# A change to a kernel

A Trainium2 kernel in raw Bass. Each change is traced through the code before it is run; then its result is given, and at the end why.

## The inputs

From the reference program:

~~~python
D_MODEL = 1024
BATCH = 1
SEQ = 512
DEPTH = 1
MEM_LEN = 256
CONV_W = 512
CONV_WIDTH = 3
ATT_HEADS = 8
ATT_DH = 64
ATT_W = ATT_HEADS * ATT_DH
MOBA_BLOCK = 256
MOBA_TOPK = 3
Q_CHUNK = 16
MEM_HEADS = 4
MEM_DH = 128
MEM_W = MEM_HEADS * MEM_DH
NUM_BUCKETS = 32
MAX_EXACT = NUM_BUCKETS // 2
MAX_DISTANCE = 1024
D_FF = 2816
FFN_CONV_WIDTH = 3
N_BRANCHES = 3
RMS_EPS = 1e-6
NEG = -1e30
IN_SPLITS = [CONV_W, CONV_W, CONV_W, ATT_W, ATT_W, ATT_W, MEM_W, D_MODEL, D_MODEL, D_MODEL]
IN_COLS = sum(IN_SPLITS)
IN_OFFSETS = list(np.cumsum(IN_SPLITS)[:-1])
HG_HEADS = 4
HG_DK = 128
HG_DV = 128
HG_WIDTH = HG_HEADS * HG_DV
SA_HEADS = 4
SA_DH = 64
SA_WIDTH = SA_HEADS * SA_DH
MEM_DH_2 = 64
MEM_WIDTH = MEM_HEADS * MEM_DH_2
MIX_WIDTH = HG_WIDTH + SA_WIDTH + MEM_WIDTH
IDX_HEADS = 8
IDX_DH = 64
TOPK_MAX = 256
N_MEM = 256
D_FF_2 = -(-8 * D_MODEL // (3 * 256)) * 256
CHUNK = 64
Q_BLOCK = 128
EPS = 1e-6
IN_WIDTH = sum(IN_SIZES)
f32 = jnp.float32
def setup_inputs(seed=0):
    out = dict(first_inputs(seed))
    for name, value in second_inputs(seed + 1).items():
        if name != "x":
            out[name + "_2"] = value
    return out
def setup_inputs(seed=0):
    import zlib
    import numpy as np
    out = dict(_drawn_inputs(seed))
    spreads = {}
    factors = {'g_mem': 7.573,
     'b_gate': 8.0,
     'ffn_conv_b': 5.857,
     'norm_mix_2': 6.531,
     'norm_mem_2': 41.967,
     'norm_ffn_2': 16.492,
     'hg_out_gain_2': 21.643,
     'sa_q_gain_2': 141.559,
     'sa_k_gain_2': 97.483,
     'mem_q_gain_2': 37.76,
     'mem_k_gain_2': 46.289}
    for name, (base, spread) in spreads.items():
        noise = np.random.default_rng([zlib.crc32(name.encode()), seed]).standard_normal(out[name].shape)
        drawn = base * np.exp(spread * noise) if base else spread * noise
        out[name] = __import__('jax').numpy.asarray(drawn.astype(out[name].dtype))
    for name, factor in factors.items():
        out[name] = (out[name] * factor).astype(out[name].dtype)
    return out
~~~

## The kernel

This version passes the check below. Parts that the changes do not touch are left out, as marked.

~~~python
import math
from contextlib import ExitStack
import numpy as np
import concourse.bass as bass
from concourse import mybir
F32 = mybir.dt.float32
F32R = mybir.dt.float32r
U8 = mybir.dt.uint8
ACT = mybir.ActivationFunctionType
ALU = mybir.AluOpType
AX = mybir.AxisListType
P = 128
D = 1024
KT = D // P
S = 512
TT = S // P
M = 256
MT = M // P
# ... lines 19 to 22 left out
HEADS, DH = 8, 64
MHEADS, MDH = 4, 128
NB, NB_EXACT, NB_DIST = 32, 16, 1024
HG, HDK = 4, 128
SAH = 4
# ... lines 28 to 53 left out
UNITS = ([("mem", h, i, M) for h in range(MHEADS) for i in range(TT)]
# ... lines 55 to 58 left out
UNIT0 = {"mem": 0, "att": 16, "mem_2": 48, "sa": 64}
IDX = [(i, h) for i in range(1, TT) for h in range(IDXH)]
S_BANKS, S_BANKS_2, T_BANK, O_BANK, R_BANK, TAIL_BANK = (4, 5, 0, 1), (4, 5, 0), 6, 7, 1, 1
MIX_MEM, MIX_HG, MIX_SA = 0, 256, 768
# ... lines 63 to 67 left out
LAG = 3
# ... lines 69 to 102 left out
class Slot:
    def __init__(self, bank, before, ready, load, per=0, ready_per=0):
        self.bank, self.before, self.ready, self.load = bank, before, ready, load
        self.per, self.ready_per = per, ready_per
def plan_banks():
    used, told = [0] * 8, [0] * 8
    slot = {}
    def use(key, bank, load=None):
        if load is None:
            told[bank] += 1
        slot[key] = Slot(bank, used[bank], told[bank] if load is None else load + 1, load)
        used[bank] += 1
    def tiles(name, n, banks=(0, 1, 2, 3), first=None, per=1):
        for t in range(n):
            last = first is not None and t % per == per - 1
            use((name, t), banks[t % len(banks)], first + t // per if last else None)
    def together(name, first):
        for t in range(4):
            use((name, t), (4, 5, 2, 3)[t], {1: first, 3: first + 1}.get(t))
    def loop(name, banks, times, ends, loads):
        own = [b for c, b in enumerate(banks) if c not in ends]
        for c, b in enumerate(banks):
            if c in ends:
                slot[name, c] = Slot(b, used[b] + banks[:c].count(b), ends[c] + 1, ends[c], banks.count(b), loads)
            else:
                earlier = [x for e, x in enumerate(banks[:c]) if e not in ends].count(b)
                slot[name, c] = Slot(b, used[b] + banks[:c].count(b), told[b] + earlier + 1, None, banks.count(b),
# ... lines 130 to 134 left out
    def norm(k):
        use(("sum", k), 7)
        use(("spread", k), 7)
    def attention(kind, n):
        for s in range(n):
            w = UNIT0[kind] + s
            if kind == "mem_2":
                use(("S", w), S_BANKS_2[(s // 2 if s < SAH * TT else s + 1) % 3])
# ... lines 143 to 150 stand in the diff
                if kind == "att":
                    use(("R", g), R_BANK)
    tiles("mem_k", 4, first=0, per=2)
    use(("spread", "mem"), 6)
    tiles("mem_v", 4, (4, 5, 7, 6), first=2, per=2)
    tiles("qm", 4, first=FIRST["qm"], per=2)
    use(("spread", "x"), 6)
    tiles("bias", 2, (4, 5))
    attention("mem", MHEADS * TT)
    tiles("v", 8, (2, 3), first=FIRST["v"], per=4)
    use(("q", 0), 0)
    for t in range(1, 4):
        use(("q", t), t, FIRST["q"] + t // 2 if t % 2 else None)
    tiles("k", 4, first=FIRST["k"], per=2)
    attention("att", HEADS * TT)
    tiles("cc", 4, (2, 3), first=FIRST["cc"], per=2)
    tiles("cv", 4, (2, 3), first=FIRST["cv"], per=2)
    tiles("cb", 4, (2, 3), first=FIRST["cb"], per=2)
    loop("branch", [0, 1, 2, 3, 4, 5, 6, 7] * 2, 3,
         {c: FIRST["branch"] + m for m, c in enumerate((1, 3, 7, 9, 11, 15))}, 6)
    tiles("w_out", KT, first=FIRST["w_out"], per=2)
    norm("mix")
    use(("mem_k2", 0), 6, FIRST["mem_k2"])
    together("up_first", FIRST["up"])
    norm("ffn")
    tiles("up_second", 4, first=FIRST["up"] + 2, per=2)
# ... lines 177 to 179 left out
    tiles("mem_v2", 2, first=FIRST["mem_v2"], per=2)
    together("iq", FIRST["iq"])
    norm("x_2")
    use(("ik", 0), 6, FIRST["idx"])
    use(("iw", 0), 1)
    for w in range(len(IDX)):
        use(("idx", w), 4 + w % 4)
    tiles("turn_km", 2, (2, 3))
    tiles("hf", 4, first=FIRST["hf"], per=2)
    tiles("hq", 4, first=FIRST["hq"], per=2)
    for t in range(16):
        use((LEVEL_LOADS[t // 4], t % 4), t % 3, FIRST["sq"] + t // 4 if t % 4 == 3 else None)
    for name in TURNS.values():
        tiles(name, 2, (3,))
    tiles("self", HG, (4, 5, 6, 7))
    for lv in range(LEVELS):
        tiles(("level", lv), 2, (4 + 2 * (lv % 2), 5 + 2 * (lv % 2)))
    attention("mem_2", 2 * SAH * TT)
    tiles("hi", 8, (2, 3), first=FIRST["hi"], per=4)
    tiles("hg", 8, (2, 3), first=FIRST["hg"], per=4)
# ... lines 200 to 206 stand in the diff
    loop("up_2", [0, 1, 2, 3], FT // 2 - 1, {1: FIRST["up_2"] + 2, 3: FIRST["up_2"] + 3}, 2)
    loop("down_2", [0, 1, 2, 3], 2, {1: FIRST["down_2"] + 2, 3: FIRST["down_2"] + 5}, 6)
    return slot
class Chain:
    def __init__(self, engine, sem):
        self.engine, self.sem, self.n, self.add = engine, sem, 0, 0
# ... lines 213 to 222 left out
def build(nc, A, out):
    slot = plan_banks()
    ctx = ExitStack()
    with ctx:
        base = (nc.sbuf_base + 63) // 64 * 64
        K = 1024
        def at(name, offset, shape, dt=F32):
            return nc.alloc_sbuf_tensor_at(name, [P, *shape], dt, offset=base + offset)
# ... lines 231 to 242 left out
        ident = at("ident", small + 2816, [P])
        ones = at("ones", small + 3328, [P])
        st = at("st", small + 3840, [6, 16])
        mx = at("mx", small + 4224, [8, 4])
        q_root = at("q_root", small + 1280, [2, 2, 16])
        sums = at("sums", small + 1536, [2, 2 * TT])
        AR = small + 4352
# ... lines 250 to 290 left out
        mix = at("mix", AR, [TT, D])
        g_tok = [at("g_tok0", AR + 64 * K, [TT, COLS]), at("g_tok1", AR + 26 * K, [TT, COLS])]
        abs_z = at("abs_z", AR + 16 * K, [HG * S])
        km_tok = at("km_tok", AR + 24 * K, [MT, M])
        km_sq = at("km_sq", AR + 18 * K, [MT, M])
        kmT = [at("kmT_even", AR + 26 * K, [2, M]), at("kmT_odd", AR + 24 * K, [2, M])]
        vm = at("vm", AR + 28 * K, [MT, M])
# ... lines 298 to 317 left out
        sfx = at("sfx", AR, [HG * S])
        z = [at(f"z{s}", AR + (32 - 24 * s) * K, [HG * S]) for s in range(2)]
        kT = at("kT", AR + 40 * K, [TT - 1, HG, HDK])
        hg_sq = [at(f"hg_sq{s}", AR + (20 + 2 * s) * K, [S]) for s in range(2)]
        th = [at(f"th{s}", AR + (24 + s) * K, [COLS]) for s in range(2)]
        mo_hi = at("mo_hi", AR + 16 * K, [KT, S], F32R)
        mo_lo = at("mo_lo", AR + 72 * K, [KT, S], F32R)
# ... lines 325 to 330 stand in the diff
        def sem(name):
            return ctx.enter_context(nc.semaphore(name))
        raw_full = [sem(f"raw_full{s}") for s in range(2)]
        hi_ready = sem("hi_ready")
        lo_ready = sem("lo_ready")
        minus_hi = sem("minus_hi")
        lo_added = sem("lo_added")
        w_used = sem("w_used")
        bank_ready = [sem(f"bank_ready{b}") for b in range(8)]
        bank_free = [sem(f"bank_free{b}") for b in range(8)]
# ... lines 341 to 351 left out
        root_ready = sem("root_ready")
        scaled = sem("scaled")
        inv_ready = sem("inv_ready")
        gated = sem("gated")
        conv_done = sem("conv_done")
        rounded = sem("rounded")
        split = sem("split")
# ... lines 359 to 365 stand in the diff
        x_ready = sem("x_ready")
        seed = sem("seed")
        act_gate = sem("act_gate")
        prod = sem("prod")
        a_up = sem("a_up")
        a_down = sem("a_down")
        relu_used = sem("relu_used")
# ... lines 373 to 389 left out
        def turn(key, i=None):
            return slot[key].before if i is None else slot[key].before + slot[key].per * i
        def completion(key, i=None):
            s_ = slot[key]
            value = s_.ready if i is None else s_.ready + s_.ready_per * i
            return (bank_ready[s_.bank] if s_.load is None else w_used), value
        def scores(w):
            unit, _, _, keys = UNITS[w]
            return slice(w % 2 * M, (w % 2 + 1) * M) if unit == "mem_2" else slice(0, keys)
        def values(w, width):
            return slice(w % 2 * width, (w % 2 + 1) * width) if w >= UNIT0["att"] else slice(0, width)
        def B(key):
            return bank[slot[key].bank]
        @block.sync
        def _(sp):
            def load(n):
                sp.dma_start(raw[n % 2][:, :], A["weights"][n, :, :]).then_inc(raw_full[n % 2], 16)
            def stream(first, last, by_dma=0):
# ... lines 408 to 417 left out
                if (last - first) % 2:
                    sp.wait_ge(lo_ready, last - 2 - by_dma)
                    load(last - 1)
            def toeplitz(pair):
                if pair >= 2:
                    sp.wait_ge(neg_max, UNIT0["att"] + 2 * TT * (pair - 1))
# ... lines 424 to 440 left out
            sp.dma_start(ident[:, :], A["ident"]).then_inc(const_in, 16)
# ... lines 442 to 451 left out
            sp.wait_ge(bank_free[slot["bias", 1].bank], turn(("bias", 1)) + 1)
# ... lines 453 to 475 left out
            for j in range(KT):
                sp.wait_ge(bank_free[j % 4], turn(("down_2", j % 4), j // 4) + 1)
# ... lines 478 to 480 left out
        def _(pool):
# ... lines 482 to 485 left out
            last = ("O", "att", HEADS // 2 - 1)
            pool.wait_ge(bank_free[slot[last].bank], turn(last) + 1)
# ... lines 488 to 497 left out
            pool.wait_ge(bank_free[slot["spread", "x_2"].bank], turn(("spread", "x_2")) + 1)
# ... lines 499 to 519 left out
        def _(act):
            link = Chain(act, act_step)
            n = {"sq": 0, "heads": 0, "x": 0}
            def ready(key, i=None):
                act.wait_ge(*completion(key, i))
            def frees(key, ins):
                ins.then_inc(bank_free[slot[key].bank], 1)
            def round_w(m, i=None, per=0):
# ... lines 528 to 536 left out
                nc.scalar.activation(w_hi[PLACE[m]][:, :], raw[m % 2][:, :], ACT.Copy).then_inc(hi_ready, 1)
# ... lines 538 to 553 left out
            def raised(hi, src, gain, j):
                nc.scalar.activation(hi, src, ACT.Copy, scale=vcol(gain, j)).then_inc(rounded, 1)
            def keep_rms(name, dst, tokens=S):
                ready(("spread", name))
                frees(("spread", name), nc.scalar.activation(dst[:, 0:tokens], B(("spread", name))[:, 0:tokens],
                                                             ACT.Copy))
            def tokens_out(name, dst, first=0, count=TT):
                for t in range(first, first + count):
                    ready((name, t))
                    frees((name, t), nc.scalar.activation(dst(t), B((name, t))[:, 0:COLS], ACT.Copy,
                                                          scale=st[:, 5, t % TT:t % TT + 1]))
            def turned(name, tiles, dst, scale=1.0):
                for j in tiles:
                    ready((name, j))
                    nc.scalar.activation(dst(j), B((name, j))[:, :], ACT.Copy, scale=scale).then_inc(rounded, 1)
            def attention_turned(kind, turned_to, depth, out, between):
                group, count = GROUP[kind], UNIT0["att"] - UNIT0["mem"] if kind == "mem" else HEADS * TT
                for s in range(count + LAG):
                    if s >= LAG:
                        w = UNIT0[kind] + s - LAG
                        _, h, i, keys = UNITS[w]
                        ready(("T", w))
                        if (s - LAG) % group == 0 and (s - LAG) // group >= depth:
                            ready(("O", kind, (s - LAG) // group - depth))
                        frees(("T", w), nc.scalar.activation(
                            turned_to(h, i), B(("T", w))[:, 0:keys].rearrange("p (c t) -> p c t", t=P), ACT.Copy))
                    if s < count:
                        w = UNIT0[kind] + s
                        keys = UNITS[w][3]
                        act.wait_ge(neg_max, w + 1)
                        src = row[w % NLP][:, 0:keys]
                        if kind == "mem":
                            src = B(("S", w))[:, 0:keys]
                            if w >= NLP:
                                ready(("T", w - NLP))
                        nc.scalar.activation(row[w % NLP][:, 0:keys], src, ACT.Exp, bias=mx[:, w % 8, 1:2],
                                             scale=MDH ** -0.5 if kind == "mem" else 1.0,
                                             accum_out=mx[:, w % 8, 2:3] if kind == "mem" else
                                             sums[:, s // group % 2, s % group:s % group + 1]).then_inc(exp_ready, 1)
                    if s > group + LAG and (s - LAG - 1) % group == 0:
                        out((s - LAG - 1) // group - 1)
                    between(s)
                out(count // group - 1)
            def attention(kind, count, between=None):
                rb, tb = row_2, pT_2
                for s in range(count + LAG):
                    if s >= LAG:
# ... lines 601 to 610 stand in the diff
                        keys = UNITS[w][3]
                        act.wait_ge(neg_max, w + 1)
                        unit, h, i, _ = UNITS[w]
                        rb = row_m if unit == "mem_2" else row_2
                        src = rb[w % NLP][:, 0:keys]
                        if unit == "mem_2":
                            src = B(("S", w))[:, scores(w)]
# ... lines 618 to 625 stand in the diff
                nc.scalar.activation(dst, src, ACT.Square).then_inc(heads_sq, 1)
            def head_root(width):
                n["heads"] += 1
                root(width, heads_ms, n["heads"])
            def wait_own(key):
                act.wait_ge(bank_free[slot[key].bank], turn(key) + 1)
            act.wait_ge(set_up, 1)
            nc.scalar.activation(st[:, 4, 15:16], ones[:, 0:1], ACT.Sqrt)
            act.wait_ge(vec_in, 16)
            for c in range(3):
                act.wait_ge(lead_in[c], 16)
                piece = slice(PIECES[c], PIECES[c + 1])
                nc.scalar.activation(w_hi[0][:, :].rearrange("p (k c) -> p k c", k=KT)[:, piece, :], lead[:, piece, 1, :],
                                     ACT.Copy).then_inc(hi_ready if c == 2 else hi_piece, 1)
                for j in range(PIECES[c], PIECES[c + 1]):
                    raised(mn_hi[:, j, :], lead[:, j, 0, :], "g_mem", j)
            def token_squares(src, count, first):
                for t in range(count):
                    ins = nc.scalar.activation(src[:, t, :], src[:, t, :], ACT.Square,
                                               accum_out=st[:, 4, first + t:first + t + 1])
                ins.then_inc(tok_sums, 1)
            act.wait_ge(raw_full[1], 16)
            for half_ in range(2):
                cut = slice(half_ * SLOT // 2, (half_ + 1) * SLOT // 2)
                nc.scalar.activation(w_hi[1][:, cut], raw[1][:, cut], ACT.Copy).then_inc(hi_ready if half_ else hi_piece, 1)
            round_w(2)
            act.wait_ge(mem_tok_in, 16)
            token_squares(mem_tok, MT, 8)
            root(MT, mean_ready, 1)
# ... lines 655 to 690 left out
            def mem_out(g):
# ... lines 692 to 694 left out
                nc.scalar.activation(br_hi[:, 8 + g, :], B(("O", "mem", g))[:, :], ACT.Copy).then_inc(rounded, 1)
# ... lines 696 to 705 left out
            for j in range(4):
                wait_own(("O", "att", j))
                nc.scalar.activation(br_hi[:, 4 + j, :], q[:, j, :], ACT.Copy).then_inc(rounded, 1)
            for t in range(4):
                wait_own(("cb", t))
                nc.scalar.activation(br_hi[:, t, :], cy[:, t, :], ACT.Copy).then_inc(rounded, 1)
            def merged_hi(j):
                act.wait_ge(merge_add, 4 + 16 + j + 1)
                nc.scalar.activation(br_hi[:, j, :], merged[:, j, :], ACT.Copy).then_inc(rounded, 1)
            def gates(i, last=False):
                for half in range(2):
                    for m in range(3):
                        round_w(FIRST["branch"] + 3 * half + m + 1, i, 6)
                        for t in range(2 * m, 2 * m + 2) if m < 2 else ():
                            c = 8 * half + t
                            act.wait_ge(bank_free[slot["branch", c].bank], turn(("branch", c), i) + 1)
# ... lines 722 to 763 left out
            def up_turn(name, it, i=None):
                for m in range(2):
# ... lines 766 to 769 left out
                    for c in (2 * m, 2 * m + 1):
                        key = (name, c)
                        act.wait_ge(bank_free[slot[key].bank], turn(key, i) + 1)
# ... lines 773 to 830 left out
            nc.scalar.activation(iwT[64:64 + IDXH, :], B(("ik", 0))[64:64 + IDXH, :], ACT.Copy).then_inc(iw_rows, 1)
# ... lines 832 to 840 left out
            for w, (i, h) in enumerate(IDX):
# ... lines 842 to 844 left out
                keys = P * (i + 1)
# ... lines 846 to 923 left out
            def value_gate_tail(s):
                if TAIL + 7 <= s < TAIL + 11:
                    c = s - TAIL - 7
                    ready(("o_hg", c))
                    frees(("o_hg", c), nc.scalar.activation(mix[:, c, MIX_HG:MIX_SA], B(("o_hg", c))[:, :], ACT.Copy))
# ... lines 929 to 931 left out
                    nc.scalar.activation(hg_sq[c % 2][:, :], mix[:, c, MIX_HG:MIX_SA], ACT.Square).then_inc(squared, 1)
# ... lines 933 to 938 left out
                if s % 2 == 0 and 18 <= s <= 32:
# ... lines 940 to 944 left out
                    nc.scalar.activation(g_tok[t // TT][:, t % TT, :],
                                         B(("hg", t))[:, 0:COLS], ACT.Copy, scale=half_)
# ... lines 947 to 949 left out
                    frees(("hg", t), ins)
# ... lines 951 to 954 left out
                        minus_part(FIRST["hi"] + s // 8 + 1, part)
                if TAIL <= s < TAIL + 3:
                    c = s - TAIL
                    ready(("turn_kd", c))
                    frees(("turn_kd", c), nc.scalar.activation(kT[:, c, :, :], B(("turn_kd", c))[:, :]
                                                               .rearrange("p (h d) -> p h d", d=HDK), ACT.Copy))
# ... lines 961 to 967 stand in the diff
            turned("turn_mix", range(6, KT), lambda j: mo_hi[:, j, :])
            for m in range(4):
                round_w(FIRST["w_out_2"] + m + 1)
                for j in (2 * m, 2 * m + 1):
                    if j == KT - 1:
                        round_w(FIRST["up_2"] + 1)
# ... lines 974 to 979 left out
            def up_2_turn(name, i=None):
# ... lines 981 to 983 left out
                for c in range(2):
                    act.wait_ge(bank_free[slot[name, c].bank], turn((name, c), i) + 1)
# ... lines 986 to 990 left out
                for c in range(2):
                    act.wait_ge(prod, FT + 2 * it + (c + 1))
                    nc.scalar.activation(a_hi[:, bass.ds(1024 * it + 512 * c, 512)], y[2 + c][:, :], ACT.Copy
# ... lines 994 to 1000 left out
        def _(dve):
            link = Chain(dve, dve_step)
            n = {"sum": 0, "root": 0, "low": 0, "heads": 0, "inv": 0, "scaled": 0}
            def ready(key, i=None):
                dve.wait_ge(*completion(key, i))
            def frees(key, ins):
                ins.then_inc(bank_free[slot[key].bank], 1)
            def wait_free(key, i=None):
                dve.wait_ge(bank_free[slot[key].bank], turn(key, i) + 1)
# ... lines 1010 to 1038 left out
            def inverse_root(width, spread=False):
# ... lines 1040 to 1046 left out
                last = nc.vector.scalar_tensor_tensor(out=r, in0=rr, scalar=1.5, in1=r, op0=ALU.add, op1=ALU.mult)
                if spread:
                    n["inv"] += 1
                    last.then_inc(inv_ready, 1)
# ... lines 1051 to 1068 left out
            def low_part(lo, src, hi, key=None):
                n["low"] += 1
                dve.wait_ge(rounded, n["low"])
                nc.vector.tensor_tensor(lo, src, hi.bitcast(F32), ALU.subtract).then_inc(split, 1)
                if key is not None:
                    dve.wait_ge(split, n["low"])
                    dve.sem_inc(bank_free[slot[key].bank], 1)
            def low_gained(lo, src, gain, hi, j):
                n["low"] += 1
                dve.wait_ge(rounded, n["low"])
# ... lines 1079 to 1129 left out
            def attention_turned(kind, bias_of, between):
                count = UNIT0["att"] - UNIT0["mem"] if kind == "mem" else HEADS * TT
                for s in range(count + LAG + 1):
                    if s < count:
                        w = UNIT0[kind] + s
                        _, h, i, keys = UNITS[w]
# ... lines 1136 to 1144 left out
                            frees(("S", w), nc.vector.tensor_tensor_reduce(
                                out=row[w % NLP][:, 0:keys], in0=S_, in1=bias_of(h, i), scale=1.0, scalar=-3e38,
                                op0=ALU.add, op1=ALU.max, accum_out=mx[:, w % 8, 0:1]))
# ... lines 1148 to 1150 left out
                    if kind == "att" and s > 8 and (s - 9) % 8 == 0:
                        f = (s - 9) // 8
                        dve.wait_ge(exp_ready, UNIT0["att"] + 8 * f + 8)
                        link(nc.vector.reciprocal(sums[:, f % 2, :], sums[:, f % 2, :]))
                        nc.vector.tensor_copy(inverse[:, :].rearrange("p (u d) -> p u d", d=64),
                                              sums[:, f % 2, :].unsqueeze(2).to_broadcast([P, 2 * TT, 64])
                                              ).then_inc(inverse_ready, 1)
                    if kind == "att" and s > 8 + LAG and (s - LAG - 1) % 8 == 0:
                        scale_pair((s - LAG - 1) // 8 - 1)
                    if kind == "mem" and 1 <= s < count + 1:
                        w = UNIT0[kind] + s - 1
                        p_ = row[w % NLP][:, 0:UNITS[w][3]]
                        dve.wait_ge(exp_ready, w + 1)
                        link(nc.vector.reciprocal(mx[:, w % 8, 3:4], mx[:, w % 8, 2:3]))
                        nc.vector.tensor_scalar(p_, p_, mx[:, w % 8, 3:4], None, ALU.mult).then_inc(p_ready, 1)
                    between(s)
            def attention(kind, count, bias_of, dst, between=None):
                rb = row_2
                for s in range(count + LAG + 1):
                    if s < count and UNITS[UNIT0[kind] + s][0] == "mem_2":
                        if s % 2 == 0:
                            w = UNIT0[kind] + s
                            _, h, i, _ = UNITS[w]
                            a = w % 8
                            ready(("S", w + 1))
                            link(nc.vector.reduce_max(mx[:, a:a + 2, 0], B(("S", w))[:, :]
                                                      .rearrange("p (e k) -> p e k", e=2), AX.X))
                            nc.vector.tensor_tensor(mx[:, a:a + 2, 1], mx[:, a:a + 2, 0],
                                                    q_root[:, 1, 1, SAH * i + h:SAH * i + h + 2], ALU.mult
                                                    ).then_inc(neg_max, 2)
                    elif s < count:
                        w = UNIT0[kind] + s
                        _, h, i, keys = UNITS[w]
                        ready(("S", w))
                        S_ = B(("S", w))[:, 0:keys]
                        scale = q_root[:, 0, 1, SAH * i + h:SAH * i + h + 1]
                        ready(("T", w - NLP))
                        frees(("S", w), nc.vector.tensor_tensor_reduce(
                            out=rb[w % NLP][:, 0:keys], in0=S_, in1=bias_of(h, i), scale=1.0, scalar=-3e38,
                            op0=ALU.add, op1=ALU.max, accum_out=mx[:, w % 8, 0:1]))
# ... lines 1191 to 1197 stand in the diff
                            a = (w - 1) % 8
                            dve.wait_ge(exp_ready, w + 1)
                            link(nc.vector.reciprocal(mx[:, a:a + 2, 3], mx[:, a:a + 2, 2]))
                            ready(("O", w))
                            nc.vector.tensor_tensor(
                                dst(h, i, unit).rearrange("p (e d) -> p e d", e=2),
                                B(("O", w))[:, 0:P].rearrange("p (e d) -> p e d", e=2),
                                mx[:, a:a + 2, 3:4].to_broadcast([P, 2, 64]), ALU.mult
                                ).then_inc(bank_free[slot["O", w].bank], 2)
                    if between is not None:
                        between(s)
            def turned(name, tiles, hi, lo):
                for j in tiles:
                    low_part(lo(j), B((name, j))[:, :], hi(j), (name, j))
# ... lines 1212 to 1242 left out
            for j in range(KT):
# ... lines 1244 to 1246 left out
                if j in (4, 6):
                    for t in (2, 3) if j == 4 else (0, 1):
                        dve.wait_ge(bank_free[6], turn(("spread", "mem")) + 1)
# ... lines 1250 to 1318 left out
            wait_free(("O", "att", HEADS // 2 - 1))
# ... lines 1320 to 1324 left out
            def merges(i, last=False):
                for half in range(2):
# ... lines 1327 to 1335 left out
                    for t in range(4):
# ... lines 1337 to 1341 left out
                        dve.sem_inc(bank_free[4 + t], 1)
# ... lines 1343 to 1367 left out
            residual("mix", in_tile, "g_post_mix", "g_pre_ffn", (w_used, FIRST["mem_k2"] + 1))
# ... lines 1369 to 1423 left out
            dve.wait_ge(bank_free[3], turn(("down", 3), 1) + 1)
# ... lines 1425 to 1427 left out
            def head_norm(src, sq, tokens, keep=None):
# ... lines 1429 to 1440 left out
                nc.vector.tensor_tensor(heads(src), heads(src), st[:, 2, 0:width].unsqueeze(2)
                                        .to_broadcast([P, width, 64]), ALU.mult).then_inc(heads_norm, 1)
# ... lines 1443 to 1456 left out
            for w, (i, h) in enumerate(IDX):
                keys = P * (i + 1)
# ... lines 1459 to 1549 left out
            def value_gate_tail(s):
# ... lines 1551 to 1559 left out
                if TAIL + 3 <= s < TAIL + 6:
                    c = s - TAIL - 3
                    ready(("state", c))
                    if c == 0:
                        link(nc.vector.tensor_copy(state[:, 0, :, :], B(("state", 0))[:, :]
                                                   .rearrange("p (h d) -> p h d", d=HDK)))
                    else:
# ... lines 1567 to 1570 left out
                        link(ins)
                    dve.sem_inc(bank_free[slot["state", c].bank], 1)
# ... lines 1573 to 1579 left out
                if s == NORM_HG - 1:
                    dve.wait_ge(summed, n["sum"])
                    link(nc.vector.tensor_scalar(st[:, 0, :], st[:, 0, :], 1.0 / HDK, EPS, ALU.mult, ALU.add))
# ... lines 1583 to 1592 left out
                if NORM_HG + 2 <= s < NORM_HG + 2 + TT:
                    c = s - NORM_HG - 2
                    dve.wait_ge(gate_done, TT + c + 1)
                    wait_free(("o_hg", c))
                    for h in range(HG):
                        o_ = mix[:, c, MIX_HG + h * HDK:MIX_HG + (h + 1) * HDK]
                        ins = nc.vector.scalar_tensor_tensor(
                            out=o_, in0=o_, scalar=st[:, 2, HG * c + h:HG * c + h + 1],
# ... lines 1601 to 1607 stand in the diff
                      between=value_gate_tail)
            for j in range(2, KT):
                if j < 6:
                    low_gained(mo_lo[:, j, :], B(("turn_mix", j))[:, :], "hg_out_gain", mo_hi[:, j, :], 0)
                    dve.wait_ge(split, n["low"])
                    dve.sem_inc(bank_free[slot["turn_mix", j].bank], 1)
                else:
                    turned("turn_mix", (j,), lambda j: mo_hi[:, j, :], lambda j: mo_lo[:, j, :])
            for m in range(4):
                split_w(FIRST["w_out_2"] + m + 1)
                for j in (2 * m, 2 * m + 1):
                    ready(("w_out_2", j))
                    frees(("w_out_2", j), nc.vector.tensor_tensor(x[:, j, :], B(("w_out_2", j))[:, :], x[:, j, :],
# ... lines 1621 to 1665 left out
        def _(pe):
            n = {"inv": 0, "heads": 0}
            def claim(key, i=None):
                if slot[key].before or i is not None:
                    pe.wait_ge(bank_free[slot[key].bank], turn(key, i))
            def done(key, ins):
                ins.then_inc(completion(key)[0], 1)
# ... lines 1673 to 1730 left out
            def together(name, first, fresh, norm_name, lag):
                for step in range(KT + lag):
                    for group in ((0, 1),) if lag == 0 else ((0,), (1,)):
# ... lines 1734 to 1742 left out
                        pe.wait_ge(rounded, fresh + kt + 1)
# ... lines 1744 to 1766 left out
            def head_pair(first):
                unit, h, i, keys = UNITS[first]
# ... lines 1769 to 1771 left out
                for e in range(2):
                    rows = slice(64 * e, 64 * e + 64)
                    done(("S", first + e), nc.tensor.matmul(
                        B(("S", first + e))[:, 0:keys], q[rows, t, i * P:(i + 1) * P], k[rows, t, 0:keys],
                        start=True, stop=True))
            def attention_turned(kind, make_scores, outputs, between):
                group, count = GROUP[kind], UNIT0["att"] - UNIT0["mem"] if kind == "mem" else HEADS * TT
                for s in range(count + LAG + 1):
                    u_ = UNIT0[kind] + s - LAG
                    if kind == "mem" and LAG <= s < count + LAG:
                        pe.wait_ge(exp_ready, u_ + 1)
                        pe.sem_inc(bank_free[slot["S", u_].bank], 1)
                    if s < count:
                        make_scores(UNIT0[kind] + s)
                    if LAG <= s < count + LAG:
                        claim(("T", u_))
                        if kind == "mem":
                            pe.wait_ge(p_ready, u_ + 1)
                        else:
                            pe.wait_ge(exp_ready, u_ + 1)
                        for c in range(UNITS[u_][3] // P):
                            ins = nc.tensor.transpose(B(("T", u_))[:, c * P:(c + 1) * P],
                                                      row[u_ % NLP][:, c * P:(c + 1) * P], ident[:, :])
                        done(("T", u_), ins)
                    if s > LAG and (s - LAG) % group == 0:
                        key = ("O", kind, (s - LAG) // group - 1)
                        claim(key)
                        pe.wait_ge(bank_free[T_BANK], turn(("T", u_ - 1)) + 1)
                        done(key, outputs(key[2], B(key)))
                    between(s)
# ... lines 1802 to 1807 stand in the diff
                        pe.sem_inc(bank_free[slot["S", u_].bank], 1)
                    if s < count and UNITS[UNIT0[kind] + s][0] == "mem_2":
                        if s % 2 == 0:
                            claim(("S", UNIT0[kind] + s))
                            for u_ in (UNIT0[kind] + s, UNIT0[kind] + s + 1):
                                q_, k_ = qk(*UNITS[u_])
                                done(("S", u_), nc.tensor.matmul(B(("S", u_))[:, scores(u_)], q_, k_, start=True,
                                                                 stop=True))
                    elif s < count:
                        u_ = UNIT0[kind] + s
                        unit, h, i, keys = UNITS[u_]
                        claim(("S", u_))
                        q_, k_ = qk(unit, h, i, keys)
                        done(("S", u_), nc.tensor.matmul(B(("S", u_))[:, 0:keys], q_, k_, start=True, stop=True))
                    if LAG <= s < count + LAG:
                        u_ = UNIT0[kind] + s - LAG
                        keys = UNITS[u_][3]
                        claim(("T", u_))
                        rb = row_m if UNITS[u_][0] == "mem_2" else row_2
                        pe.wait_ge(exp_ready, u_ + 1)
                        for c in range(keys // P):
# ... lines 1829 to 1835 stand in the diff
                            claim(("O", u_))
                        pe.wait_ge(bank_free[slot["T", u_].bank], turn(("T", u_)) + 1)
                        for c in range(keys // P):
                            v_ = vv(unit, h, c)
                            ins = nc.tensor.matmul(B(("O", u_))[:, values(u_, v_.shape[-1])], tb[u_ % 2][:, c, :], v_,
                                                   start=c == 0, stop=c == keys // P - 1)
                        done(("O", u_), ins)
                    if between is not None:
                        between(s)
            def turns(name, count, src, blocks):
                for j in range(count):
                    claim((name, j))
                    for t in range(blocks):
                        ins = nc.tensor.transpose(B((name, j))[:, t * P:(t + 1) * P], src(j, t), ident[:, :])
                    done((name, j), ins)
            def wait_all(name, keys):
                for key in keys:
                    pe.wait_ge(bank_free[slot[name, key].bank], turn((name, key)) + 1)
            for c in range(2):
                claim(("mem_k", c))
            for kt in range(KT):
                if kt == PIECES[2]:
                    weights(0)
                elif kt in PIECES:
# ... lines 1860 to 1922 left out
            def mem_scores(w_):
                _, h, i, keys = UNITS[w_]
                claim(("S", w_))
                done(("S", w_), nc.tensor.matmul(B(("S", w_))[:, 0:keys], qm[:, h, i * P:(i + 1) * P], mk[:, h, :],
                                                 start=True, stop=True))
# ... lines 1928 to 1933 left out
            def all_read(kind, count):
                for w_ in range(UNIT0[kind] + count - 4, UNIT0[kind] + count):
                    pe.wait_ge(bank_free[slot["O", w_].bank], turn(("O", w_)) + 1)
# ... lines 1937 to 1957 left out
            def att_outputs(f, o):
                claim(("R", f))
                pe.wait_ge(inverse_ready, f + 1)
# ... lines 1961 to 2046 left out
            pe.wait_ge(split, LOW_END["mem_2"])
# ... lines 2048 to 2156 left out
            def tail(k):
                if 0 <= k < 3:
# ... lines 2159 to 2162 left out
                    for h in range(HG):
                        ins = nc.tensor.transpose(B(("turn_kd", c))[:, h * P:(h + 1) * P], chunk(kk, h, c), ident[:, :])
                    done(("turn_kd", c), ins)
                elif 3 <= k < 6:
                    c = k - 3
                    claim(("state", c))
                    pe.wait_ge(bank_free[slot["turn_kd", c].bank], turn(("turn_kd", c)) + 1)
# ... lines 2170 to 2173 left out
                elif 6 <= k < 10:
# ... lines 2175 to 2185 left out
            def mix_turn(j):
                claim(("turn_mix", j))
                for t in range(TT):
                    ins = nc.tensor.transpose(B(("turn_mix", j))[:, t * P:(t + 1) * P], mix[:, t, j * P:(j + 1) * P],
                                              ident[:, :])
                done(("turn_mix", j), ins)
            def value_gate_tail(s):
                for p_ in range(4 * s, 4 * s + 4) if s < 2 * SAH * TT else ():
                    t, kt = divmod(p_, KT)
                    ld, key, ts = FIRST["hi"] + t // TT, (("hi", "hg")[t // 8], t % 8), slice(t % TT * P, (t % TT + 1) * P)
                    if kt == 0:
                        weights(ld)
                        claim(key)
                    ins = product(B(key)[:, 0:COLS], h_hi[:, kt, ts], h_lo[:, kt, ts], w(ld, 1)[:, kt, :],
                                  w(ld, 0)[:, kt, :], kt == 0, kt == KT - 1)
# ... lines 2201 to 2209 stand in the diff
                      lambda unit, h, i, keys: ((pair(mqT, h, i * P, (i + 1) * P), pair(kmT[h % 2], h, 0, M))
                                                if unit == "mem_2" else
                                                (pair(sqT, h, i * P, (i + 1) * P), pair(skT[h % 2], h, 0, keys))),
                      lambda unit, h, c: (vm if unit == "mem_2" else sv)[:, c, h * 64:(h + 1) * 64],
                      value_gate_tail)
            def out_product(c, kt):
# ... lines 2216 to 2220 left out
                ins = product(B(key)[:, :], w(ld, 1)[:, kt, cs], w(ld, 0)[:, kt, cs], mo_hi[:, kt, :], mo_lo[:, kt, :],
# ... lines 2222 to 2225 left out
            mix_turn(2)
            for j in range(3, KT):
                if j == 6:
                    all_read("sa", SAH * TT)
                mix_turn(j)
# ... lines 2231 to 2235 left out
            for m in range(1, 4):
                weights(FIRST["w_out_2"] + m)
                for c in range(2):
                    key = ("w_out_2", 2 * m + c)
                    claim(key)
                    done(key, feature_tile(B(key), FIRST["w_out_2"] + m, c, lambda kt: mo_hi[:, kt, :],
                                           lambda kt: mo_lo[:, kt, :]))
            together("up_2_first", FIRST["up_2"], LOW_END["turn_mix"], "ffn_2", 3)
# ... lines 2244 to 2265 left out
def mixed_rows(w):
    hg, sa, mem = w[:HG * HDK], w[HG * HDK:HG * HDK + SAH * 64], w[HG * HDK + SAH * 64:]
# ... lines 2268 to 2328 left out
~~~

## The check

Each version is built for the chip and then run in the instruction-level simulator with its race detector on. The run must end, and the outputs must be finite and agree with the reference within bounds. A version can fail by a data race, a semaphore race, a deadlock, NaN or inf, wrong values, a read of memory that it has not written, or a refusal by the build. The simulator fills memory that was never written with NaN and refuses most reads of bytes that still belong to an earlier tile.

## Change 1, to the kernel above

~~~diff
--- before.py
+++ after.py
@@ -143,8 +143,12 @@
             else:
                 use(("S", w), S_BANKS[s % 4] if kind == "mem" else S_BANKS[s % 3])
             use(("T", w), T_BANK)
-            if kind == "mem_2":
+            if kind == "mem_2" and s >= SAH * TT:
                 use(("O", w), O_BANK)
+            elif kind == "mem_2":
+                if s % (2 * TT) == 2 * TT - 1:
+                    use(("R2", s // (2 * TT)), O_BANK)
+                    use(("O2", s // (2 * TT)), O_BANK)
             elif s % GROUP[kind] == GROUP[kind] - 1:
                 g = s // GROUP[kind]
                 use(("O", kind, g), O_BANK)
@@ -200,7 +204,8 @@
     tiles("turn_kd", TT - 1, (TAIL_BANK,))
     tiles("state", TT - 1, (TAIL_BANK,))
     tiles("o_hg", TT, (TAIL_BANK,))
-    tiles("turn_mix", KT)
+    for j in range(2, KT):
+        use(("turn_mix", j), j % 4)
     tiles("w_out_2", KT, (4, 5, 0, 1), first=FIRST["w_out_2"], per=2)
     together("up_2_first", FIRST["up_2"])
     norm("ffn_2")
@@ -325,6 +330,8 @@
         aT = at("aT", 96 * K, [HG, TT * P])
         row_m = [at(f"row_m{s}", AR + (40 + s) * K, [M]) for s in range(NLP)]
         row_2 = [at(f"row_2{s}", AR + (72 + 2 * s) * K, [S]) for s in range(NLP)]
+        pT_pair = [at(f"pT_pair{e}", AR + (20 + 24 * e) * K, [MT, S]) for e in range(2)]
+        inverse_2 = at("inverse_2", AR + 96 * K, [S])
         pT_2 = [at(f"pT_2{s}", AR + (46 + 50 * s) * K, [TT, P]) for s in range(2)]
         assert base + AR + 98 * K <= nc.sbuf_usable_end, (base, AR, nc.sbuf_usable_end)
         bank = [ctx.enter_context(nc.psum_tensor(f"bank{b}", [P, 512], F32)) for b in range(8)]
@@ -359,7 +366,7 @@
         neg_max = sem("neg_max")
         exp_ready = sem("exp_ready")
         p_ready = sem("p_ready")
-        inverse_ready = sem("inverse_ready")
+        inverse_ready, inverse_2_ready = sem("inverse_ready"), sem("inverse_2_ready")
         bias_saved = sem("bias_saved")
         toep_in = [sem("toep_in0"), sem("toep_in1")]
         merge_add = sem("merge_add")
@@ -601,10 +608,19 @@
                         w = UNIT0[kind] + s - LAG
                         keys = UNITS[w][3]
                         ready(("T", w))
-                        if w >= UNIT0[kind] + 2:
-                            ready(("O", w - 2))
+                        unit, h, i, _ = UNITS[w]
+                        if unit == "mem_2":
+                            if w >= UNIT0["mem_2"] + 2 * TT:
+                                ready(("O2", 0))
+                            copy_to = pT_pair[h % 2][:, :, i * P:(i + 1) * P]
+                        else:
+                            if w >= UNIT0["sa"] + 2:
+                                ready(("O", w - 2))
+                            else:
+                                ready(("O2", 1))
+                            copy_to = tb[w % 2][:, 0:keys // P, :]
                         frees(("T", w), nc.scalar.activation(
-                            tb[w % 2][:, 0:keys // P, :], B(("T", w))[:, 0:keys].rearrange("p (c t) -> p c t", t=P),
+                            copy_to, B(("T", w))[:, 0:keys].rearrange("p (c t) -> p c t", t=P),
                             ACT.Copy))
                     if s < count:
                         w = UNIT0[kind] + s
@@ -618,8 +634,18 @@
                             if w >= UNIT0[kind] + NLP:
                                 ready(("T", w - NLP))
                         scale = q_root[:, int(unit == "mem_2"), 0, SAH * i + h:SAH * i + h + 1]
+                        total = mx[:, w % 8, 2:3]
+                        if unit == "mem_2":
+                            f = s // (2 * TT)
+                            total = sums[:, f, s % (2 * TT):s % (2 * TT) + 1]
                         nc.scalar.activation(rb[w % NLP][:, 0:keys], src, ACT.Exp, bias=mx[:, w % 8, 1:2], scale=scale,
-                                             accum_out=mx[:, w % 8, 2:3]).then_inc(exp_ready, 1)
+                                             accum_out=total).then_inc(exp_ready, 1)
+                    if s in (2 * TT + 2, 4 * TT + 2):
+                        f = (s - 2) // (2 * TT) - 1
+                        ready(("R2", f))
+                        frees(("R2", f), nc.scalar.activation(
+                            mix[:, :, MIX_MEM + f * P:MIX_MEM + (f + 1) * P],
+                            B(("R2", f))[:, :].rearrange("p (t d) -> p t d", d=P), ACT.Copy))
                     if between is not None:
                         between(s)
             def head_squares(src, dst):
@@ -961,7 +987,12 @@
                 if s == NORM_HG:
                     head_root(HG * TT)
                 if s > 2 * SAH * TT:
-                    turned("turn_mix", (s - 2 * SAH * TT - 1,), lambda j: mo_hi[:, j, :])
+                    j = s - 2 * SAH * TT - 1
+                    if j < 2:
+                        wait_own(("O2", j))
+                        nc.scalar.activation(mo_hi[:, j, :].rearrange("p (t d) -> p t d", d=P),
+                                             mix[:, :, MIX_MEM + j * P:MIX_MEM + (j + 1) * P], ACT.Copy
+                                             ).then_inc(rounded, 1)
             round_w(FIRST["hi"] + 1)
             attention("mem_2", 2 * SAH * TT, value_gate_tail)
             turned("turn_mix", range(2, 6), lambda j: mo_hi[:, j, :], vcol("hg_out_gain", 0))
@@ -1191,7 +1222,21 @@
                         wait_free(("S", w))
                         nc.vector.tensor_scalar(mx[:, w % 8, 1:2], mx[:, w % 8, 0:1], scale, None, ALU.mult
                                                 ).then_inc(neg_max, 1)
-                    if s >= LAG + 1:
+                    if s in (2 * TT + 1, 4 * TT + 1):
+                        f = (s - 1) // (2 * TT) - 1
+                        dve.wait_ge(exp_ready, UNIT0["mem_2"] + 2 * TT * (f + 1))
+                        link(nc.vector.reciprocal(sums[:, f, :], sums[:, f, :]))
+                        nc.vector.tensor_copy(inverse_2[:, :].rearrange("p (u d) -> p u d", d=64),
+                                              sums[:, f, :].unsqueeze(2).to_broadcast([P, 2 * TT, 64])
+                                              ).then_inc(inverse_2_ready, 1)
+                    if s in (2 * TT + LAG + 2, 4 * TT + LAG + 2):
+                        f = s // (2 * TT) - 1
+                        wait_free(("R2", f))
+                        ready(("O2", f))
+                        pair_ = mix[:, :, MIX_MEM + f * P:MIX_MEM + (f + 1) * P]
+                        frees(("O2", f), nc.vector.tensor_tensor(
+                            pair_, B(("O2", f))[:, :].rearrange("p (t d) -> p t d", d=P), pair_, ALU.mult))
+                    if s >= SAH * TT + LAG + 1:
                         w = UNIT0[kind] + s - LAG - 1
                         if w % 2:
                             unit, h, i, _ = UNITS[w - 1]
@@ -1601,7 +1646,10 @@
                             in1=g_tok[h // 2][:, c, h % 2 * HDK:(h % 2 + 1) * HDK], op0=ALU.mult, op1=ALU.mult)
                     ins.then_inc(hg_scaled, 1)
                 if s > 2 * SAH * TT + 1:
-                    turned("turn_mix", (s - 2 * SAH * TT - 2,), lambda j: mo_hi[:, j, :], lambda j: mo_lo[:, j, :])
+                    j = s - 2 * SAH * TT - 2
+                    low_part(mo_lo[:, j, :].rearrange("p (t d) -> p t d", d=P),
+                             mix[:, :, MIX_MEM + j * P:MIX_MEM + (j + 1) * P],
+                             mo_hi[:, j, :].rearrange("p (t d) -> p t d", d=P))
             attention("mem_2", 2 * SAH * TT, lambda h, i: sel[:, i, 0:P * (i + 1)] if i else causal[:, :],
                       lambda h, i, unit: mix[:, i, (MIX_MEM if unit == "mem_2" else MIX_SA) + h * 64:
                                              (MIX_MEM if unit == "mem_2" else MIX_SA) + (h + 2) * 64],
@@ -1802,6 +1850,26 @@
             def attention(kind, count, qk, vv, between=None):
                 rb, tb = row_2, pT_2
                 for s in range(count + LAG + 1):
+                    if s in (2 * TT + 2, 4 * TT + 2):
+                        f = (s - 2) // (2 * TT) - 1
+                        claim(("R2", f))
+                        pe.wait_ge(inverse_2_ready, f + 1)
+                        for i in range(TT):
+                            ins = nc.tensor.transpose(B(("R2", f))[:, i * P:(i + 1) * P],
+                                                      inverse_2[:, i * P:(i + 1) * P], ident[:, :])
+                        done(("R2", f), ins)
+                    if s in (2 * TT + LAG, 4 * TT + LAG):
+                        f = (s - LAG) // (2 * TT) - 1
+                        last = ("T", UNIT0["mem_2"] + 2 * TT * (f + 1) - 1)
+                        claim(("O2", f))
+                        pe.wait_ge(bank_free[slot[last].bank], turn(last) + 1)
+                        for c in range(MT):
+                            for e in range(2):
+                                h = 2 * f + e
+                                ins = nc.tensor.matmul(B(("O2", f))[64 * e:64 * e + 64, :],
+                                                       vm[:, c, h * DH:(h + 1) * DH], pT_pair[e][:, c, :],
+                                                       start=c == 0, stop=c == MT - 1)
+                        done(("O2", f), ins)
                     if LAG <= s < count + LAG and UNITS[UNIT0[kind] + s - LAG][0] == "mem_2":
                         u_ = UNIT0[kind] + s - LAG
                         pe.wait_ge(exp_ready, u_ + 1)
@@ -1829,7 +1897,7 @@
                             ins = nc.tensor.transpose(B(("T", u_))[:, c * P:(c + 1) * P],
                                                       rb[u_ % NLP][:, c * P:(c + 1) * P], ident[:, :])
                         done(("T", u_), ins)
-                    if s >= LAG + 1:
+                    if s >= SAH * TT + LAG + 1:
                         u_ = UNIT0[kind] + s - LAG - 1
                         unit, h, i, keys = UNITS[u_]
                         if u_ % 2 == 0:
@@ -2201,9 +2269,6 @@
                     if kt == KT - 1:
                         done(key, ins)
                 tail(s - TAIL)
-                if s in (2 * SAH * TT, 2 * SAH * TT + 1):
-                    pe.wait_ge(bank_free[O_BANK], turn(("O", UNIT0["sa"] - 1)) + 1)
-                    mix_turn(s - 2 * SAH * TT)
             wait_all("turn_mq", range(2))
             pe.wait_ge(padded, 4)
             attention("mem_2", 2 * SAH * TT,
~~~

### Trace

1. The diff, hunk by hunk.
   - plan_banks, attention: mem_2 units lose their per-unit O turns on bank 7. At s=7 and s=15 they add ("R2",f) and ("O2",f) on bank 7. The sa units keep ("O",w).
   - turn_mix: only j=2..7 remain, on bank j%4.
   - Buffers: pT_pair[0] at AR+20K and pT_pair[1] at AR+44K (4 KiB each), inverse_2 at AR+96K (2 KiB).
   - Semaphore inverse_2_ready.
   - ACT attention: T copies of mem_2 go to pT_pair, with waits on O2; exp sums go to `sums`; R2 is copied into mix at s=10 and s=18.
   - ACT tail: mo_hi[0..1] come from mix instead of turn_mix.
   - DVE attention: reciprocal and broadcast at s=9 and 17, O2 multiply at s=13 and 21, old output step from s=20.
   - DVE tail: low_part for j=0,1 from mix.
   - PE attention: R2 at s=10 and 18, O2 at s=11 and 19, old O products from s=20.
   - PE tail: two mix_turn calls and their bank 7 wait are removed.

2. Constants: TT=4, SAH*TT=16, LAG=3, MT=2, count=32, UNIT0 mem_2=48, sa=64. So `s in (2 * TT + LAG + 2, 4 * TT + LAG + 2)` is s=13 and 21, and `s >= SAH * TT + LAG + 1` is s>=20.

3. Bank 7 turns. Let b be the number of uses before attention("mem_2"). The plan gives R2,0 b; O2,0 b+1; R2,1 b+2; O2,1 b+3; O,64 b+4; O,65 b+5; O,66 b+6. PE issues R2,0 (s=10), O2,0 (s=11), R2,1 (s=18), O2,1 (s=19), O,64 (s=20), so plan order and issue order agree. R2 is freed once by ACT, O2 once by DVE, and each sa pair by `then_inc(bank_free[slot["O", w].bank], 2)`. The counts close.

4. First pair, does it run? DVE at s=9 waits for exp_ready 56, met by ACT at s=7, and signals inverse_2_ready 1. PE at s=10 turns the inverse. ACT at s=10 copies it out and frees R2,0. PE at s=11 claims O2,0 and waits for T 55, freed by ACT at s=10. ACT at s=11, w=56, waits `ready(("O2", 0))`, which PE gave at the top of s=11. DVE at s=13 first needs nothing from S, since s is odd and the unit is mem_2; it multiplies and frees O2,0. The next claim on bank 7 is R2,1 at PE s=18, so DVE has plenty of room. No cycle here.

5. Second pair up to O2,1. DVE at s=17 needs S 65 (PE s=17) and exp_ready 64 (ACT s=15). PE at s=18 claims R2,1 at b+2, satisfied by DVE s=13. ACT at s=18 needs T 63 (PE s=18) and neg_max 67 (DVE s=18, after S 66 of PE s=18), then frees R2,1. PE at s=19 claims O2,1 at b+3 and T 63 is free. This also closes, so O2,1 is produced.

6. Who frees O2,1, and when is it needed? PE at s=20 first makes S 68 and T 65. T 65 needs T 64 freed by ACT at s=19; ACT there waits `ready(("O2", 1))`, given at PE s=19, so this is met. PE then reaches the output section: u_ = 48+20-3-1 = 64, `if u_ % 2 == 0:` holds, and `claim(("O", u_))` waits for bank_free[7] >= b+4. The four earlier frees are R2,0, O2,0, R2,1 and O2,1, so the claim needs O2,1 freed.

7. Does DVE reach that free with PE stopped at s=20? The only free of O2,1 is in DVE's block at s=21 (f = 21//8 - 1 = 1). In the same loop body the score section stands before it. At s=21 the branch `elif s < count:` takes w = 69, an sa unit, and executes `ready(("S", w))`. S 69 is on S_BANKS_2[(21+1)%3], bank 5, and its completion comes from PE's `done(("S", u_), ...)` with u_ = UNIT0 + s, which is s=21. PE makes no sa score ahead of its own step, because `elif s < count: u_ = UNIT0[kind] + s` is the only producer.
   So PE at s=20 waits for DVE's O2,1 free at s=21, and DVE at s=21 waits for PE's S 69 at s=21. The two waits form a cycle.

8. Could something break the cycle? ACT increments bank_free[7] only for R2, once per f, already counted. The next sa pair's increment of 2 follows `ready(("O", w))`, which needs the blocked products. bank_ready[5] is told once per S turn there; DVE's value for S 69 is one above S 66's, so earlier completions do not meet it. DVE's queue is in order and the wait for S 69 precedes the multiply. In the version before, O 62/63 were freed at DVE s=19 (w=63), before PE's s=20 claim; the new placement is two steps later. At s=20 DVE needs only S 68, made before the claim, so the placement at 21 is what closes the loop.

9. Could a race come earlier? pT_pair[0] covers AR+20K..24K, shared with hg_sq and mo_hi[2..3]. hg_sq is written after o_hg tiles at TAIL+7, behind PE's tail; the value of TAIL is left out. pT_pair[1] covers AR+44K..48K, shared with kT[2] (AR+44K..46K) and pT_2[0] (AR+46K..48K). kT[1] already covers row_m2 and row_m3 (if NLP is 4), read until PE s=18, so kT[2] falls at s>=19, behind a turn_kd issued after O2,1; the Trainium skill's TensorE page says matmuls start and complete in program order. pT_2[0] is first written for w=64, after `ready(("O2", 1))`.
   inverse_2 shares bytes with pT_2[1]; w=65 also waits for O2,1. The second inverse_2 write (DVE s=17) follows wait_free(R2,0) at DVE s=13, behind the first turns. These close.

10. Operands. O2 writes partitions 0..63 and 64..127 of bank 7, each half with its own start and stop. By the Trainium skill's PSUM page the zero region covers the written 32-partition quadrants only, so the second half's start leaves the first half's bits alone. The DVE multiply has one PSUM and one SBUF input, and the R2 copy is PSUM to SBUF. All are legal.
    inverse_2 block u holds unit u of the pair, and its turn gives rows 64e+d for token block i if units run pair, i, e. The UNITS lines that fix this are left out.

11. The tail. mo_hi[0] at ACT s=33 follows T 78, so row_2[0] (unit 76) was read before DVE overwrites its bytes through mo_lo[0]. This closes, but is not reached.

12. Weighing. The cycle of step 7 is met at PE s=20 on every schedule, since both waits are in queue order and no other increment serves either. The unit order of step 10 and the value of TAIL are only open points. The forecast is a deadlock: PE waits for bank 7 while DVE waits for score 69.

Verdict before the run: it deadlocks (chance of passing: 4 in 100).

### Result

The version deadlocked.

~~~text
DeadlockException: Deadlock detected!
simulate(): machine quiescent with 6 timeline(s) still parked — deadlock:
  Core 0: ACT waits for PE, PE waits for ACT.
  The program has branches, so an instruction said to be still to come may never run.
  Core 0: ACT is stuck at I-1872 (EventSemaphore, just before kernel.py:622): bank_ready6 (Sem113) is 84 and must be >= 85. PE I-9281 (Matmult, kernel.py:1897) would add 1, but comes 22 instructions after I-9255, where PE is stuck; 13 more instructions would add to it.
  Core 0: PE is stuck at I-9255 (EventSemaphore, just before kernel.py:1908): bank_free7 (Sem122) is 36 and must be >= 37. ACT I-2054 (Activation, kernel.py:565) would add 1, but comes 106 instructions after I-1872, where ACT is stuck; 10 more instructions would add to it.
  Core 0: PL is stuck at I-518 (DMACopy, kernel.py:524): minus_hi (Sem104) is 12 and must be >= 13. ACT I-1916 (Activation, kernel.py:549) would add 1, but comes 25 instructions after I-1872, where ACT is stuck; 1 more instruction would add to it.
  Core 0: SP is stuck at I-406 (DMACopy, kernel.py:413): lo_added (Sem105) is 192 and must be >= 224. PL I-518 (DMACopy, kernel.py:524) would add 16, but PL is stuck at it; 1 more instruction would add to it.
  Core 0: DVE is stuck at I-4151 (TensorCopy, kernel.py:1609): bank_ready1 (Sem108) is 16 and must be >= 17. PE I-9276 (Matmult, kernel.py:2239) would add 1, but comes 19 instructions after I-9255, where PE is stuck; 7 more instructions would add to it.
~~~

## Trying a fix

Step 7: PE, needing bank_free7 >= 37 before `kernel.py:1908`, is at `claim(("O", u_))` for unit 64. DVE parks one step earlier, at s=20 on bank_ready1, still before the multiply at s=21 that frees `("O2", 1)`. That free must come before DVE's s=20 tail.

~~~diff
--- before.py
+++ after.py
@@ -1230,5 +1230,5 @@
                                               sums[:, f, :].unsqueeze(2).to_broadcast([P, 2 * TT, 64])
                                               ).then_inc(inverse_2_ready, 1)
-                    if s in (2 * TT + LAG + 2, 4 * TT + LAG + 2):
+                    if s in (2 * TT + LAG + 1, 4 * TT + LAG + 1):
                         f = s // (2 * TT) - 1
                         wait_free(("R2", f))
~~~

The multiplies move to s=12 and s=20, and `f` stays 0 and 1. At s=20 DVE needs S 68, issued by PE before its claim, R2,1 from ACT s=18 and O2,1 from PE s=19. Its free then gives bank_free7 its 37th count. No count or buffer changes. The remaining risk is a race over `pT_pair`, `inverse_2` or the direct `mo_hi` copies that the deadlock hid, since earlier users of those bytes are partly left out. Chance of passing: 84 in 100.

The patched version passed the check.

The pass confirms that freeing O2,1 in DVE's step 20, ahead of `between(s)`, is enough; the patched version was not run on a chip. It cures the fault: the same multiply and free run one step earlier, with no added wait. It gives up one step of slack after O2,0 and O2,1. The move from s=13 to s=12 was not tested alone, and no cycle asks for it.

## Why change 1 failed

An in-order queue must not hold an increment behind a wait that is met only after the increment's own waiter has moved on. The rule follows from the code and the message. Before the change, DVE freed O 62 and 63 at s=19, ahead of PE's claim at s=20 and of DVE's wait on state 0. A chip would wait too, likely ending in a timeout (not run).

The trace in hindsight. Steps 6 and 7 decided it: the claim lacks the free of O2,1, which DVE places at s=21.

Step 7's "DVE at s=21 waits for PE's S 69 at s=21" is false for this run: DVE parks at s=20 on state 0. S 69 would have blocked it one step later (not run). Step 8's "At s=20 DVE needs only S 68" is false: it also needs state 0, which PE makes after the claim. Step 12's forecast is right about the deadlock and PE's wait for bank 7, but "DVE waits for score 69" repeats the error of step 7. TAIL, which it calls only an open point, places the wait that parks DVE.

Step 8's "ACT increments bank_free[7] only for R2" holds inside this loop; the ACT copy that the message names adds later.

Steps 9 and 10 left TAIL and the UNITS order open. The result gives TAIL=17, and the pass of the patched version supports the unit order.

To carry over. When a bank's turn passes from one group of units to the next, place the last free of the old group against the first claim of the new. Then list every wait ahead of that free in its queue, the `between` callbacks included.
